# A change to a kernel

A Trainium2 kernel in Tile. Each change is traced through the code before it is run; then its result is given, and at the end why.

## The inputs

From the reference program:

~~~python
D_MODEL = 2048
BATCH = 1
SEQ = 256
DEPTH = 2
D_ATTN = D_MODEL
D_SSM = D_MODEL
D_MIX = D_ATTN + D_SSM
HEAD_DIM = 128
N_HEADS_ATTN = D_ATTN // HEAD_DIM
N_KV_GROUPS = 2
HEADS_PER_GROUP = N_HEADS_ATTN // N_KV_GROUPS
KV_WIDTH = N_KV_GROUPS * HEAD_DIM
CMP_BLOCK = 32
CMP_STRIDE = 16
CMP_RATIO = CMP_BLOCK // CMP_STRIDE
CMP_HIDDEN = 256
SLC_BLOCK = 64
N_SELECT = 16
WINDOW = 512
Q_BLOCK = 128
ROPE_THETA = 10000.0
NEG_INF = -1e30
SEL_FORCED = 1e4
SSM_HEAD_DIM = 64
N_HEADS_SSM = D_SSM // SSM_HEAD_DIM
N_SSM_GROUPS = 8
SSM_HEADS_PER_GROUP = N_HEADS_SSM // N_SSM_GROUPS
D_STATE = 128
CONV_WIDTH = 4
CONV_DIM = D_SSM + 2 * N_SSM_GROUPS * D_STATE
SSD_CHUNK = 256
PROJ_WIDTHS = (D_ATTN, KV_WIDTH, KV_WIDTH, KV_WIDTH, KV_WIDTH, KV_WIDTH, KV_WIDTH,
               3 * N_HEADS_ATTN, D_ATTN, CONV_DIM, N_HEADS_SSM, D_SSM)
D_PROJ = sum(PROJ_WIDTHS)
POS_OFFSET_MAX = 4096
kernel_name = "hymba_nsa_mamba2_hybrid"
_first_inputs = setup_inputs
~~~

The reference program's inputs, by name, type and shape:

~~~text
x: float32 [1, 256, 2048]
positions: int32 [1, 256]
norm_w: float32 [2, 2048]
w_in: float32 [2, 2048, 11856]
cmp_pe_k: float32 [2, 32, 128]
cmp_w1_k: float32 [2, 32, 128, 256]
cmp_w2_k: float32 [2, 256, 128]
cmp_pe_v: float32 [2, 32, 128]
cmp_w1_v: float32 [2, 32, 128, 256]
cmp_w2_v: float32 [2, 256, 128]
conv_w: float32 [2, 4, 4096]
conv_b: float32 [2, 4096]
dt_bias: float32 [2, 32]
a_log: float32 [2, 32]
d_skip: float32 [2, 32]
norm_attn_w: float32 [2, 2048]
norm_ssm_w: float32 [2, 2048]
w_out: float32 [2, 4096, 2048]
final_norm_w: float32 [2048]
~~~

## The kernel

This version passes the check below. Lines that stand in the diff are not repeated here, as marked.

~~~python
from contextlib import ExitStack
import numpy as np
import concourse.bacc as bacc
import concourse.bass as bass
import concourse.tile as tile
from concourse import mybir
from concourse._compat import with_exitstack
from concourse.bass_utils import run_bass_kernel_spmd
F32 = mybir.dt.float32
F32R = mybir.dt.float32r
I32 = mybir.dt.int32
AF = mybir.ActivationFunctionType
OP = mybir.AluOpType
SEQ, DM, DEPTH = 256, 2048, 2
NK = DM // 128
EPS = 1e-6
# ... lines 17 to 35 stand in the diff
def items():
    out = []
    n = 0
    for kind, i in coltiles():
        for hf in range(2):
            out.append(("p", kind, i, hf))
# ... lines 42 to 61 stand in the diff
    cnt = [0]
    def sb(shape, tag, dt=F32, bufs=1):
        cnt[0] += 1
        return pp.tile(shape, dt, tag=tag, name=f"{tag}_{cnt[0]}", bufs=bufs)
    def pst(tag, shape=(128, 512), bufs=1):
        cnt[0] += 1
        return qq.tile(list(shape), F32, tag=tag, name=f"p{tag}_{cnt[0]}", bufs=bufs)
    def act(out, in_, f=AF.Copy, **kw):
        ACT.activation(out, in_, f, **kw)
    def tt(out, a, b, op):
        DVE.tensor_tensor(out, a, b, op=op)
    def stt(out, a, s, b, op0, op1):
        DVE.scalar_tensor_tensor(out, a, s, b, op0=op0, op1=op1)
    def f(ap):
        return ap.bitcast(F32)
    def lo(out, full, hi):
        tt(out, full, f(hi), OP.subtract)
    def mm(out, lhsT, rhs, start, stop):
        PE.matmul(out, lhsT, rhs, start=start, stop=stop, skip_group_check=True)
    def mm3(out, ah, al, bh, bl, start, stop):
        mm(out, ah, bh, start, False)
        mm(out, ah, bl, False, False)
# ... lines 84 to 90 stand in the diff
            d = state["dma"]
            if d >= NR and (d - NR) not in consumed:
                return
# ... lines 94 to 111 stand in the diff
    nc.gpsimd.dma_start(cst, con)
    prm = sb([128, NP_], "par")
    nc.gpsimd.dma_start(prm, par[0])
    for c in range(1, 4):
        nc.gpsimd.dma_start(xT[:, 4 * c:4 * c + 4], xin[:, 4 * c:4 * c + 4])
    attn = sb([128, NK, SEQ], "att")
    reg = attn.rearrange("p a b -> p (a b)")
    posi = reg[:, 0:256].bitcast(I32)
    nc.gpsimd.dma_start(posi, bass.AP(tensor=pos.tensor, offset=pos.offset, ap=[[0, 128], [1, SEQ]]))
    pump_dma()
    ident = cst[:, C_ID:C_ID + 128]
    mk3 = cst[:, C_MK:C_MK + 384]
    ones = cst[:, C_MK + 128:C_MK + 256]
    tri = cst[:, C_MK:C_MK + 128]
    m2 = cst[:, C_M2:C_M2 + 256].rearrange("p (a b) -> p a b", a=2)
    cm = cst[:, C_CM:C_CM + 32].rearrange("p (a b) -> p a b", a=2)
    rv = cst[:, C_RV:C_RV + 1]
    i4 = cst[:, C_I4:C_I4 + 32]
    eps = sb([128, 1], "eps")
    DVE.memset(eps, EPS)
    sq = [None]
    cosT = sb([128, SEQ], "cos")
    sinT = sb([128, SEQ], "sin")
    def rope_tables():
        ang, n, r = (reg[:, 256 * j:256 * j + 256] for j in (1, 2, 3))
        DVE.tensor_copy(ang, posi)
        DVE.tensor_scalar(ang, ang, cst[:, C_IF:C_IF + 1], None, op0=OP.mult)
        MG = 12582912.0
        DVE.tensor_scalar(n, ang, float(np.float32(1 / (2 * np.pi))), MG, op0=OP.mult, op1=OP.add)
        DVE.tensor_scalar(n, n, -MG, None, op0=OP.add)
        rest = 2 * np.pi
        parts = []
        for bits in (7, 12, 12, 24):
            e = np.floor(np.log2(abs(rest)))
            q = 2.0 ** (e - bits + 1)
            c = np.round(rest / q) * q if bits < 24 else float(np.float32(rest))
            parts.append(float(c))
            rest -= c
        src = ang
        for c in parts:
            stt(r, n, -c, src, OP.mult, OP.add)
            src = r
        PI = float(np.nextafter(np.float32(np.pi), np.float32(0)))
        DVE.tensor_scalar(r, r, PI, -PI, op0=OP.min, op1=OP.max)
        act(sinT, r, AF.Sin)
        act(ang, r, AF.Sin, scale=0.5)
        tt(ang, ang, ang, OP.mult)
        DVE.tensor_scalar(cosT, ang, -2.0, 1.0, op0=OP.mult, op1=OP.add)
        DVE.tensor_scalar(sinT, sinT, cst[:, C_SG:C_SG + 1], None, op0=OP.mult)
    eR = sb([64, 32], "eR", F32R)
    act(eR, cst[0:64, C_E:C_E + 32])
# ... lines 163 to 176 stand in the diff
        mm(ps[:, :256], ones, sq_ap, True, True)
        yield
        v = sb([128, 256], "nv")
        y0 = sb([128, 256], "ny")
        act(v, ps[:, :256], AF.Identity, scale=1.0 / n, bias=eps)
# ... lines 182 to 191 stand in the diff
        if first:
# ... lines 193 to 206 stand in the diff
        for s in list(sides):
            try:
                next(s)
            except StopIteration:
                sides.remove(s)
    def after(fn):
        pending.append(fn)
    def evac(ps, dst):
# ... lines 215 to 228 stand in the diff
            for k in range(NK):
                sumsq(xT[:, k], k == 0)
# ... lines 231 to 244 stand in the diff
            ps = pst("t", bufs=2).rearrange("p (a b) -> p a b", a=4)
            for b in range(2):
                PE.transpose(ps[:, b, :], G[:, b * 128:b * 128 + 128], ident)
            yield
            W = [sb([128, 2, 32], f"gw{i}") for i in range(4)]
            x, e, z, q = W
            ea = sb([128, 32], "gea")
            tt(x, ps[:, 0:2, 64:96], prm[:, None, P_DTB:P_DTB + 32].to_broadcast([128, 2, 32]), OP.add)
            act(gates, ps[:, 0:2, 0:48], AF.Exp, scale=-1.0)
            stt(e, x, -1.0, x, OP.mult, OP.max)
            act(e, e, AF.Exp, scale=-1.0)
            act(ea, prm[:, P_AL:P_AL + 32], AF.Exp)
            yield
            DVE.tensor_scalar(gates, gates, 1.0, None, op0=OP.add)
            DVE.reciprocal(gates, gates)
            gv = gates.rearrange("p a (h b) -> p a h b", b=3)
            DVE.tensor_scalar(gv[:, 0, :, 0], gv[:, 0, :, 0], rv, None, op0=OP.mult)
            yield
            DVE.tensor_scalar(z, e, 2.0, None, op0=OP.add)
            DVE.reciprocal(z, z)
            tt(z, z, e, OP.mult)
            tt(e, z, z, OP.mult)
            DVE.tensor_scalar(q, e, 1.0 / 15, None, op0=OP.mult)
            for k in (13, 11, 9, 7, 5, 3):
                stt(q, q, 1.0 / k, e, OP.add, OP.mult)
            stt(q, q, 1.0, z, OP.add, OP.mult)
            DVE.tensor_scalar(q, q, 2.0, None, op0=OP.mult)
            stt(dts, x, 0.0, q, OP.max, OP.add)
            stt(z, dts, -1.0, ea[:, None, :].to_broadcast([128, 2, 32]), OP.mult, OP.mult)
            yield
            ps = pst("t", bufs=2)
            mm(ps[0:32, 0:256], z[:, 0, :], mk3[:, 0:256], True, False)
# ... lines 277 to 282 stand in the diff
            yield
            ps = pst("t", bufs=2)
            for b in range(2):
                PE.transpose(ps[:, b * 32:b * 32 + 32], cT[:, b * 128:b * 128 + 128], ident[0:32, 0:32])
            yield
# ... lines 288 to 299 stand in the diff
            mm(cb[:, 0:256], Bm[:, 0:128], Cm, True, True)
            mm(cb[:, 256:384], Bm[:, 128:256], Cm[:, 128:256], True, True)
            px = pst("t", bufs=2).rearrange("p (b c) -> p b c", b=2)
            for b in range(2):
                for c in range(2):
                    PE.transpose(px[:, b, c * 128:c * 128 + 128], CV[:, 2 + c, b * 128:b * 128 + 128], ident)
            yield
            cbm = reg[:, 1536:1920]
            tt(cbm, cb[:, :384], mk3, OP.mult)
            xdt = reg[:, 2048:2560].rearrange("p (b h c) -> p b h c", b=2, h=4)
            tt(xdt, px.rearrange("p b (h c) -> p b h c", h=4),
               dts[:, :, 4 * g:4 * g + 4, None].to_broadcast([128, 2, 4, 64]), OP.mult)
# ... lines 312 to 328 stand in the diff
                for j in range(2):
                    mm(py[64 * j:64 * j + 64, c], xdt[:, 0, 2 * c + j], E[:, 2 * c + j, 0:256], True, False)
                for j in range(2):
                    mm(py[64 * j:64 * j + 64, c, 128:256], xdt[:, 1, 2 * c + j], E[:, 2 * c + j, 256:384],
                       False, True)
            yield
            a = reg[:, 2560:3072].rearrange("p (c l) -> p c l", c=2)
            for c in range(2):
# ... lines 337 to 353 stand in the diff
                for r in range(2):
                    n = 16 - r
                    tt(U[:, r * 16:r * 16 + 16, g, 0:n], v[:, :, r:16],
                       pe[:, r * 16:r * 16 + 16, None].to_broadcast([128, 16, n]), OP.add)
        def cmp_side(kv, acc):
            s = sb([128, 256], "hv", bufs=2)
            act(s, acc[:, :256])
            yield
            ps = pst("t", bufs=2)
            for b in range(2):
                mm(ps[:, b * 32:b * 32 + 32], s[:, b * 128:b * 128 + 128], i4, True, True)
            yield
# ... lines 366 to 419 stand in the diff
            nm = sb([128, 2, 2, 3], "nm", bufs=2)
            sm = sb([128, 2, 2, 3], "sm", bufs=2)
# ... lines 422 to 432 stand in the diff
                return [s[:, 0:128], s[:, 128:256], s[:, 256:272],
                        s[:, 272:528].rearrange("p (a b) -> p a b", a=2),
                        s[:, 528:784].rearrange("p (a b) -> p a b", a=2), s[:, 784:800]]
            def ttr(o, i, m, acc):
                DVE.tensor_tensor_reduce(out=o, in0=i, in1=m, op0=OP.add, op1=OP.min, scale=SC,
                                         scalar=3e38, accum_out=acc)
            def masked(hh, s0, s1):
                v = views(hh)
                ins = [(s0[:, 0:128], m2[:, 1]), (s0[:, 128:256], m2[:, 1]), (s0[:, 256:272], cm[:, 0]),
                       (s1[:, :, 0:128], m2), (s1[:, :, 128:256], m2), (s1[:, 0, 256:272], cm[:, 1])]
                for j, (i, m) in enumerate(ins):
                    ttr(v[j], i, m, nm[:, hh, j // 3, j % 3:j % 3 + 1])
            def expo(hh):
                v = views(hh)
# ... lines 447 to 452 stand in the diff
            yield
            s = scores(1)
            expo(0)
            yield
            masked(1, *s)
            yield
            expo(1)
            yield
            DVE.reciprocal(sm, sm)
            gp = gates.rearrange("p a (h b) -> p h a b", b=3)[:, 2 * p:2 * p + 2]
            perm = (1, 2, 0)
            for j in range(3):
                tt(sm[:, :, :, j], sm[:, :, :, j], gp[:, :, :, perm[j]], OP.mult)
            w = S[:, :, 0:256].rearrange("p h (k c) -> p h k c", k=2)
            tt(w, w, sm[:, :, 0, 0:2, None].to_broadcast([128, 2, 2, 128]), OP.mult)
            w = S[:, :, 272:784].rearrange("p h (k c) -> p h k c", k=2)
            tt(w, w, sm[:, :, 1, 0:2, None].to_broadcast([128, 2, 2, 256]), OP.mult)
            for t, o in ((0, 256), (1, 784)):
                w = S[:, :, o:o + 16]
                tt(w, w, sm[:, :, t, 2:3].to_broadcast([128, 2, 16]), OP.mult)
            yield
            PH = sb([128, 1536], "B", F32R, bufs=2)
            PL = sb([128, 1536], "B", F32R, bufs=2)
            pts = []
            for k in range(2):
                pt = pst("t", bufs=2)
                for hh in range(2):
                    PE.transpose(pt[:, hh * 256:hh * 256 + 128], S[:, hh, 128 * k:128 * k + 128], ident)
                    PE.transpose(pt[:, hh * 256 + 128:hh * 256 + 256],
                                 S[:, hh, 272 + 256 * k:272 + 256 * k + 128], ident)
# ... lines 483 to 492 stand in the diff
                    PE.transpose(pt[:, k * 256 + hh * 128:k * 256 + hh * 128 + 128],
                                 S[:, hh, 400 + 256 * k:528 + 256 * k], ident)
            pk = pst("t", bufs=2)
            for hh in range(2):
                for t, o in ((0, 256), (1, 784)):
                    PE.transpose(pk[0:16, hh * 256 + 128 * t:hh * 256 + 128 * t + 128],
                                 S[:, hh, o:o + 16], ident)
# ... lines 500 to 509 stand in the diff
                vv = V[g][k]
                c = slice(512 * k, 512 * k + 512)
                mm3(o, vv[:, 0, 0], vv[:, 0, 1], PH[:, c], PL[:, c], k == 0, False)
            yield
            mm(o, VC[g], pcc, False, False)
            o2 = o.rearrange("p (h q) -> p h q", h=2)[:, :, 128:256]
            for k in range(2):
                vv = V[g][k]
                c = slice(1024 + 256 * k, 1280 + 256 * k)
                hv = PH[:, c].rearrange("p (h q) -> p h q", h=2)
                lv = PL[:, c].rearrange("p (h q) -> p h q", h=2)
# ... lines 521 to 527 stand in the diff
                POOL.tensor_tensor(sq[0], za[:, 0:256], za[:, 256:512], op=OP.add)
            else:
                for j in range(2):
                    POOL.tensor_tensor(sq[0], sq[0], za[:, 256 * j:256 * j + 256], op=OP.add)
            if p == 7:
# ... lines 533 to 546 stand in the diff
                evac(ps, G)
                sides.append(gd_side(G))
            elif kind in ("C", "B", "x"):
                g = i // 2 if kind == "x" else i
                if kind == "C":
                    if g % 2:
                        t = reg[:, 0:1536]
                    else:
                        t = sb([128, 1600], "A")[:, 0:1536]
                    C["CV"] = t.rearrange("p (a b) -> p a b", a=6)
                U = sb([128, 256], "hv", bufs=2)
                evac(ps, U)
                ct = {"C": 24 + i, "B": 16 + i, "x": i}[kind]
                s = {"C": 0, "B": 1, "x": 2 + i % 2}[kind]
                conv(U, C["CV"][:, s], ct)
            elif kind == "z":
                evac(ps, C["CV"][:, 4 + i % 2])
                if i % 2:
# ... lines 565 to 596 stand in the diff
            done = None
# ... lines 598 to 604 stand in the diff
                for m in range(4):
                    mm(acc[32 * m:32 * m + 32, 0:256], U[:, 4 * j + m], rw[:, m], j == 0, j == 7)
                consumed.add(i)
# ... lines 608 to 622 stand in the diff
            wh = hi_t[i].rearrange("p (k c) -> p k c", k=8)
            wl = lo_t[i].rearrange("p (k c) -> p k c", k=8)
# ... lines 625 to 637 stand in the diff
                else:
                    def fin(d=it[1], mode=it[3], ps=ps):
                        tt(xT[:, d], xT[:, d], ps[:, 0:256], OP.add)
                        tt(xT[:, d], xT[:, d], ps[:, 256:512], OP.add)
                        if mode:
                            sumsq(xT[:, d], d == 0)
                    after(fin)
        for fn in pending:
            fn()
        pending[:] = []
        while sides:
            tick()
        if L + 1 < DEPTH:
            prm_old = prm
            prm = sb([128, NP_], "par")
            nc.gpsimd.dma_start(prm, par[L + 1])
    res = []
    for _ in rms(sq[0], DM, res):
        pass
    out = attn
    for k in range(NK):
        stt(out[:, k], xT[:, k], prm[:, P_FN + k:P_FN + k + 1], res[0], OP.mult, OP.mult)
        if k % 4 == 3:
            nc.sync.dma_start(y[:, k - 3:k + 1], out[:, k - 3:k + 1])
def constants():
    c = np.zeros((128, NC_), np.float32)
    i = np.arange(128)
    tri = (i[:, None] <= i[None, :]).astype(np.float32)
    c[:, C_ID:C_ID + 128] = np.eye(128)
    c[:, C_MK:C_MK + 128] = tri
    c[:, C_MK + 128:C_MK + 256] = 1.0
    c[:, C_MK + 256:C_MK + 384] = tri
    c[:, C_M2 + 128:C_M2 + 256] = np.where(i[None, :] <= i[:, None], 0.0, NEG)
    for b in range(2):
        t = i + 128 * b
        n = np.arange(16)
        ok = (16 * n[None, :] + 31 <= t[:, None]) & (n[None, :] < 15)
        c[:, C_CM + 16 * b:C_CM + 16 * b + 16] = np.where(ok, 0.0, NEG)
    c[:, C_RV] = i >= 31
    for r in range(64):
        c[r, C_E + r % 32] = 1.0
    for r in range(128):
        c[r, C_I4 + r % 32] = 1.0
    c[:, C_IF] = np.tile((10000.0 ** (-np.arange(64, dtype=np.float64) / 64)).astype(np.float32), 2)
    c[:, C_SG] = np.where(i < 64, 1.0, -1.0)
    return c
def pack_weights(w_in, w1k, w1v, w_out):
    out = np.empty((DEPTH * NI, 128, 1024), np.float32)
    for l in range(DEPTH):
        wi = w_in[l].reshape(2, 8, 128, -1)
        wo = w_out[l].reshape(4, 8, 128, -1)
        for n, it in enumerate(ITEMS):
            dst = out[l * NI + n]
            if it[0] == "p":
                kind, i, hf = it[1:]
                d3 = dst.reshape(128, 8, 128)
                if kind == "gd":
                    d3[:] = 0.0
                    d3[:, :, 0:48] = wi[hf][:, :, O_GATE:O_GATE + 48].transpose(1, 0, 2)
                    d3[:, :, 64:96] = wi[hf][:, :, O_DT:O_DT + 32].transpose(1, 0, 2)
                else:
                    c = COL0[kind] + 128 * i
                    d3[:] = wi[hf][:, :, c:c + 128].transpose(1, 0, 2)
            elif it[0] == "w":
                w = (w1k, w1v)[it[1]][l]
                dst.reshape(128, 4, 256)[:] = w[4 * it[2]:4 * it[2] + 4].transpose(1, 0, 2)
            else:
                d, kq = it[1], it[2]
                dst.reshape(128, 8, 128)[:] = wo[kq][:, :, 128 * d:128 * d + 128].transpose(1, 0, 2)
# ... lines 707 to 713 stand in the diff
        q = p[l]
        q[:, P_NW:P_NW + 16] = cols(norm_w[l])
        q[:, P_CW:P_CW + 128] = conv_w[l].reshape(4, 32, 128).transpose(2, 1, 0).reshape(128, 128)
        q[:, P_CB:P_CB + 32] = cols(conv_b[l])
        q[:, P_DS:P_DS + 16] = cols(np.repeat(d_skip[l], 64))
        q[:, P_NA:P_NA + 16] = cols(norm_attn_w[l])
# ... lines 720 to 727 stand in the diff
    return p
def layout(x, positions, norm_w, w_in, cmp_pe_k, cmp_w1_k, cmp_w2_k, cmp_pe_v, cmp_w1_v, cmp_w2_v,
           conv_w, conv_b, dt_bias, a_log, d_skip, norm_attn_w, norm_ssm_w, w_out, final_norm_w):
    A = lambda v: np.asarray(v)
    return [
# ... lines 733 to 743 stand in the diff
    aps = [nc.dram_tensor(n, a.shape, mybir.dt.from_np(a.dtype), kind="ExternalInput").ap()
           for n, a in zip(_NAMES, arrays)]
    y = nc.dram_tensor("y", (128, NK, SEQ), F32, kind="ExternalOutput").ap()
    with tile.TileContext(nc) as tc:
        body(tc, *aps, y)
    if not nc.is_finalized():
        nc.finalize()
    r = run_bass_kernel_spmd(nc, [dict(zip(_NAMES, arrays))], core_ids=[0])
    out = np.asarray(r.results[0]["y"])
    return np.ascontiguousarray(out.transpose(2, 1, 0).reshape(1, SEQ, DM))
~~~

## The check

Each version is built for the chip and then run in the instruction-level simulator with its race detector on. The run must end, and the outputs must be finite and agree with the reference within bounds. A version can fail by a data race, a semaphore race, a deadlock, NaN or inf, wrong values, a read of memory that it has not written, or a refusal by the build. The simulator fills memory that was never written with NaN and refuses most reads of bytes that still belong to an earlier tile. Tile gives a tile its slot at its first write; tiles of one tag take their slots in the order in which the code first writes them, while other ready work may be reordered; a deadlock over slots is found when the kernel is built.

## Change 1, to the kernel above

~~~diff
--- before.py
+++ after.py
@@ -17,19 +17,20 @@
 NEG = -1e30
 O_Q, O_KC, O_VC, O_KS, O_VS, O_KW, O_VW = 0, 2048, 2304, 2560, 2816, 3072, 3328
 O_GATE, O_ZA, O_X, O_B, O_C, O_DT, O_ZS = 3584, 3632, 5680, 7728, 8752, 9776, 9808
-NX = 8
 P_NW, P_CW, P_CB, P_DS, P_NA, P_NS = 0, 16, 144, 176, 192, 208
-P_PE, P_W2, P_DTB, P_AL, P_FN, NP_ = 224, 288, 800, 832, 864, 880
+P_PE, P_DTB, P_AL, P_FN, NP_ = 224, 288, 320, 352, 368
 C_ID, C_MK, C_M2, C_CM, C_RV, C_E, C_I4, C_IF, C_SG, NC_ = 0, 128, 512, 768, 800, 801, 833, 865, 866, 867
 def coltiles():
     t = [("gd", 0)]
     for g in range(8):
         t += [("C", g), ("B", g), ("x", 2 * g), ("x", 2 * g + 1), ("z", 2 * g), ("z", 2 * g + 1)]
     t += [("kc", 0), ("kc", 1), ("vc", 0), ("vc", 1)]
-    for g in range(2):
-        t += [("ks", g), ("kw", g), ("vs", g), ("vw", g)]
+    t += [("ks", 0), ("kw", 0), ("ks", 1), ("kw", 1), ("q", 0), ("q", 1)]
+    t += [("vs", 0), ("vw", 0), ("vs", 1), ("vw", 1)]
     for p in range(8):
-        t += [("q", 2 * p), ("q", 2 * p + 1), ("za", 2 * p), ("za", 2 * p + 1)]
+        if p < 7:
+            t += [("q", 2 * p + 2), ("q", 2 * p + 3)]
+        t += [("za", 2 * p), ("za", 2 * p + 1)]
     return t
 COL0 = {"C": O_C, "B": O_B, "x": O_X, "z": O_ZS, "kc": O_KC, "vc": O_VC, "ks": O_KS,
         "kw": O_KW, "vs": O_VS, "vw": O_VW, "q": O_Q, "za": O_ZA}
@@ -42,20 +43,17 @@
             if kind in ("ks", "kw", "vs", "vw"):
                 out.append(("w", n // 8, n % 8, 0))
                 n += 1
-    for d in range(NX):
-        out += [("o", d, 2, 0), ("o", d, 3, 0)]
-    for d in range(NX):
-        out += [("o", d, 0, 1), ("o", d, 1, 1)]
-    for d in range(NX, NK):
-        out += [("o", d, kq, 2) for kq in (2, 3, 0, 1)]
+    for half in range(2):
+        for d in range(NK):
+            out += [("o", d, 2 - 2 * half, half), ("o", d, 3 - 2 * half, half)]
     return out
 ITEMS = items()
 NI = len(ITEMS)
 @with_exitstack
-def body(ctx: ExitStack, tc: tile.TileContext, wst, xin, pos, par, con, y, dbg=None):
+def body(ctx: ExitStack, tc: tile.TileContext, wst, xin, pos, w2, par, con, y):
     nc = tc.nc
     ACT, DVE, PE, POOL = nc.scalar, nc.vector, nc.tensor, nc.gpsimd
-    NR, LA, NH = 4, 2, 3
+    NR, NH, NL, LH, LL = 4, 4, 4, 2, 2
     pp = ctx.enter_context(tc.tile_pool(name="pp", bufs=1))
     qq = ctx.enter_context(tc.tile_pool(name="qq", bufs=1, space=bass.MemoryType.PSUM))
     ctx.enter_context(tc.manual_schedule())
@@ -84,7 +82,7 @@
         mm(out, al, bh, False, stop)
     wtot = DEPTH * NI
     raw, hi_t, lo_t = {}, {}, {}
-    state = {"dma": 0, "split": 0}
+    state = {"dma": 0, "hi": 0, "lo": 0}
     consumed = set()
     def pump_dma():
         while state["dma"] < wtot:
@@ -94,18 +92,21 @@
             raw[d] = sb([128, 1024], "wr", bufs=NR)
             nc.sync.dma_start(raw[d], wst[d])
             state["dma"] += 1
-    def split_to(j):
-        while state["split"] <= min(j, wtot - 1):
-            i = state["split"]
-            state["split"] += 1
-            if ITEMS[i % NI][0] == "w":
-                continue
-            hi_t[i] = sb([128, 1024], "wh", F32R, bufs=NH)
-            lo_t[i] = sb([128, 1024], "wl", F32R, bufs=NH)
-            act(hi_t[i], raw[i])
-            lo(lo_t[i], raw[i], hi_t[i])
-            consumed.add(i)
-            pump_dma()
+    def split(i):
+        while state["hi"] <= min(i + LH, wtot - 1):
+            j = state["hi"]
+            state["hi"] += 1
+            if ITEMS[j % NI][0] != "w":
+                hi_t[j] = sb([128, 1024], "wh", F32R, bufs=NH)
+                act(hi_t[j], raw[j])
+        while state["lo"] <= min(i + LL, wtot - 1):
+            j = state["lo"]
+            state["lo"] += 1
+            if ITEMS[j % NI][0] != "w":
+                lo_t[j] = sb([128, 1024], "wl", F32R, bufs=NL)
+                lo(lo_t[j], raw[j], hi_t[j])
+                consumed.add(j)
+                pump_dma()
     xT = sb([128, NK, SEQ], "xT")
     nc.gpsimd.dma_start(xT[:, 0:4], xin[:, 0:4])
     cst = sb([128, NC_], "con")
@@ -163,14 +164,13 @@
     KT = [sb([128, 2, 2, 272], f"KT{g}", F32R) for g in range(2)]
     V = [[sb([128, 2, 2, 128], f"V{g}{k}", F32R) for k in range(2)] for g in range(2)]
     VC = [sb([96, 128], f"VC{g}", F32R) for g in range(2)]
-    PC = [sb([96, 512], "PC", F32R)]
+    PC = [None]
     for t in KT:
         POOL.memset(f(t[:, :, 0, 256:272]), 0.0)
-    for t in VC + PC:
+    for t in VC:
         POOL.memset(f(t), 0.0)
     cs = sb([128, 2, 32], "cs")
     dts = sb([128, 2, 32], "dts")
-    cum2 = sb([64, SEQ], "cum2", F32R)
     gates = sb([128, 2, 48], "gates")
     def rms(sq_ap, n, res):
         ps = pst("t", bufs=2)
@@ -182,10 +182,9 @@
         act(y0, v, AF.Ln)
         act(y0, y0, AF.Exp, scale=-0.5)
         yield
-        t = sb([128, 256], "nt")
-        stt(t, v, -0.5, y0, OP.mult, OP.mult)
-        tt(t, t, y0, OP.mult)
-        stt(v, t, 1.5, y0, OP.add, OP.mult)
+        stt(v, v, -0.5, y0, OP.mult, OP.mult)
+        tt(v, v, y0, OP.mult)
+        stt(v, v, 1.5, y0, OP.add, OP.mult)
         res.append(v)
         yield
     def sumsq(x_ap, first):
@@ -193,14 +192,9 @@
             sq[0] = sb([128, 256], "SQ")
             act(sq[0], x_ap, AF.Square)
         else:
-            t = sb([128, 256], "sqt")
+            t = sb([128, 256], "ev")
             act(t, x_ap, AF.Square)
             POOL.tensor_tensor(sq[0], sq[0], t, op=OP.add)
-    def scaled(src, wcol, r, dst):
-        t = sb([128, 256], "hv", bufs=2)
-        stt(t, src, wcol, r, OP.mult, OP.mult)
-        act(dst[:, :256], t)
-        lo(dst[:, 256:], t, dst[:, :256])
     sides = []
     pending = []
     def tick():
@@ -215,14 +209,15 @@
         t = sb([128, 256], "ev")
         act(t, ps[:, 256:512])
         tt(dst, ps[:, :256], t, OP.add)
-    def rope(u, r, c, s):
+    def rope(u, c, s):
         n = u.shape[-1]
         t = sb([128, 256], "rt")
         t = t[:, :n] if len(u.shape) == 2 else t[:, :u.shape[1] * n].rearrange("p (a b) -> p a b", b=n)
         tt(t[0:64], u[64:128], s[64:128], OP.mult)
         tt(t[64:128], u[0:64], s[0:64], OP.mult)
-        tt(r, u, c, OP.mult)
-        tt(r, r, t, OP.add)
+        tt(u, u, c, OP.mult)
+        tt(u, u, t, OP.add)
+    rope_tables()
     for L in range(DEPTH):
         base = L * NI
         if L == 0:
@@ -231,14 +226,18 @@
         res = []
         for _ in rms(sq[0], DM, res):
             pass
-        split_to(base + LA - 1)
+        split(base - 1)
         h = []
         for k in range(NK):
             t = sb([128, 512], f"h{k}", F32R)
-            scaled(xT[:, k], prm[:, P_NW + k:P_NW + k + 1], res[0], t)
             h.append(t)
-        if L == 0:
-            rope_tables()
+            v = sb([128, 256], "hv", bufs=2)
+            stt(v, xT[:, k], prm[:, P_NW + k:P_NW + k + 1], res[0], OP.mult, OP.mult)
+            act(t[:, :256], v)
+            if k:
+                lo(h[k - 1][:, 256:], prev, h[k - 1][:, :256])
+            prev = v
+        lo(h[-1][:, 256:], prev, h[-1][:, :256])
         ms = [None] * NK
         C = {}
         def gd_side(G):
@@ -277,6 +276,7 @@
             mm(ps[0:32, 128:256], z[:, 1, :], tri, False, True)
             yield
             cT = sb([128, 256], "rt")[0:32]
+            cum2 = C["cum2"] = sb([96, 512], "PC", F32R)[0:64, 0:256]
             act(cum2[0:32], ps[0:32, :256])
             act(cT, ps[0:32, :256])
             lo(cum2[32:64], cT, cum2[0:32])
@@ -288,12 +288,13 @@
             DVE.tensor_copy(cs, ps[:, 0:64].rearrange("p (a b) -> p a b", a=2))
         def conv(U, dst, ct):
             w = prm[:, P_CW + 4 * ct:P_CW + 4 * ct + 4]
-            act(dst, U, AF.Identity, scale=w[:, 3:4], bias=prm[:, P_CB + ct:P_CB + ct + 1])
+            DVE.tensor_scalar(dst, U, w[:, 3:4], prm[:, P_CB + ct:P_CB + ct + 1], op0=OP.mult, op1=OP.add)
             for tap in (2, 1, 0):
                 s = 3 - tap
                 stt(dst[:, s:], U[:, :256 - s], w[:, tap:tap + 1], dst[:, s:], OP.mult, OP.add)
         def ssm_side(g, CV):
             act(CV, CV, AF.Silu)
+            yield
             yield
             cb = pst("b1")
             Bm, Cm = CV[:, 1], CV[:, 0]
@@ -312,17 +313,21 @@
             yield
             pc = pst("b2", (128, 1024)).rearrange("p (h l) -> p h l", h=4)
             for hh in range(4):
-                mm(pc[:, hh], eR[:, 4 * g + hh:4 * g + hh + 1].to_broadcast([64, 128]), cum2, True, True)
+                mm(pc[:, hh], eR[:, 4 * g + hh:4 * g + hh + 1].to_broadcast([64, 128]), C["cum2"], True, True)
             E = sb([128, 1536], "B", bufs=2).rearrange("p (h l) -> p h l", h=4)
             yield
             for hh in range(4):
                 c = 4 * g + hh
                 act(E[:, hh, 0:256], pc[:, hh], AF.Relu, scale=-1.0, bias=cs[:, 0, c:c + 1])
                 act(E[:, hh, 256:384], pc[:, hh, 128:256], AF.Relu, scale=-1.0, bias=cs[:, 1, c:c + 1])
+                if hh == 1:
+                    yield
             yield
             act(E, E, AF.Exp, scale=-1.0)
             yield
+            yield
             tt(E, E, cbm[:, None, :].to_broadcast([128, 4, 384]), OP.mult)
+            yield
             yield
             py = pst("o").rearrange("p (c l) -> p c l", c=2)
             for c in range(2):
@@ -337,17 +342,28 @@
                 stt(a[:, c], CV[:, 2 + c], prm[:, P_DS + 2 * g + c:P_DS + 2 * g + c + 1], py[:, c],
                     OP.mult, OP.add)
             tt(a, a, CV[:, 4:6], OP.mult)
+            yield
             s = reg[:, 3072:3584].rearrange("p (c l) -> p c l", c=2)
             act(s, a, AF.Square)
-            POOL.tensor_tensor(s[:, 0], s[:, 0], s[:, 1], op=OP.add)
+            yield
+            tt(s[:, 0], s[:, 0], s[:, 1], OP.add)
+            yield
             yield
             res = []
             yield from rms(s[:, 0], 256, res)
+            m = reg[:, 3584:4096].rearrange("p (c l) -> p c l", c=2)
+            for c in range(2):
+                k = 2 * g + c
+                stt(m[:, c], a[:, c], prm[:, P_NS + k:P_NS + k + 1], res[0], OP.mult, OP.mult)
+            yield
             for c in range(2):
                 k = 2 * g + c
                 ms[k] = sb([128, 512], f"s{k}", F32R)
-                scaled(a[:, c], prm[:, P_NS + k:P_NS + k + 1], res[0], ms[k])
-                yield
+                act(ms[k][:, :256], m[:, c])
+            yield
+            for c in range(2):
+                k = 2 * g + c
+                lo(ms[k][:, 256:], m[:, c], ms[k][:, :256])
         def build_U(kc, U, pe):
             for g in range(2):
                 v = kc[:, g].rearrange("p (c i) -> p i c", i=16)
@@ -366,54 +382,62 @@
             hd = sb([128, 2, 32], "hd")
             act(hd, ps[:, 0:64].rearrange("p (a b) -> p a b", a=2), AF.Silu)
             yield
-            w2 = prm[:, P_W2 + 256 * kv:P_W2 + 256 * kv + 256].rearrange("p (a b) -> p a b", a=2)
+            wc = C["w2"][:, 2 * kv:2 * kv + 2]
             ps = pst("t", bufs=2)
             if kv == 0:
                 for b in range(2):
-                    mm(ps[:, 0:32], w2[:, b], hd[:, b], b == 0, b == 1)
+                    mm(ps[:, 0:32], wc[:, b], hd[:, b], b == 0, b == 1)
                 yield
                 u = sb([128, 2, 16], "cu")
-                r = sb([128, 2, 16], "cr")
                 act(u, ps[:, 0:32].rearrange("p (a b) -> p a b", a=2))
                 bc = [t[:, None, 31::16].to_broadcast([128, 2, 15]) for t in (cosT, sinT)]
-                rope(u[:, :, 0:15], r[:, :, 0:15], bc[0], bc[1])
+                rope(u[:, :, 0:15], bc[0], bc[1])
+                yield
                 for g in range(2):
-                    act(KT[g][:, 0, 0, 256:271], r[:, g, 0:15])
-                    lo(KT[g][:, 1, 0, 256:271], r[:, g, 0:15], KT[g][:, 0, 0, 256:271])
+                    act(KT[g][:, 0, 0, 256:271], u[:, g, 0:15])
+                    lo(KT[g][:, 1, 0, 256:271], u[:, g, 0:15], KT[g][:, 0, 0, 256:271])
+                C["kcmp"] = 1
             else:
                 for g in range(2):
                     for b in range(2):
-                        mm(ps[0:16, g * 128:g * 128 + 128], hd[:, b, g * 16:g * 16 + 16], w2[:, b],
+                        mm(ps[0:16, g * 128:g * 128 + 128], hd[:, b, g * 16:g * 16 + 16], wc[:, b],
                            b == 0, b == 1)
                 yield
                 for g in range(2):
                     act(VC[g][0:16], ps[0:16, g * 128:g * 128 + 128])
                     act(VC[g][32:48], ps[0:16, g * 128:g * 128 + 128])
                     lo(VC[g][64:80], ps[0:16, g * 128:g * 128 + 128], VC[g][0:16])
+                C["vcmp"] = 1
         def k_side(u, g, b):
-            r = sb([128, 256], "hv", bufs=2)
-            rope(u, r, cosT, sinT)
-            yield
-            r = r.rearrange("p (a b) -> p a b", a=2)
+            yield
+            rope(u, cosT, sinT)
+            yield
+            u = u.rearrange("p (a b) -> p a b", a=2)
             c = slice(128 * b, 128 * b + 128)
-            act(KT[g][:, 0, :, c], r)
-            lo(KT[g][:, 1, :, c], r, KT[g][:, 0, :, c])
+            act(KT[g][:, 0, :, c], u)
+            yield
+            lo(KT[g][:, 1, :, c], u, KT[g][:, 0, :, c])
         def v_side(u, g, b):
+            yield
             ps = pst("t", bufs=2)
             for t in range(2):
                 PE.transpose(ps[:, t * 128:t * 128 + 128], u[:, t * 128:t * 128 + 128], ident)
             yield
             p3 = ps[:, 0:256].rearrange("p (a b) -> p a b", a=2)
             act(V[g][b][:, :, 0], p3)
+            yield
             lo(V[g][b][:, :, 1], p3, V[g][b][:, :, 0])
-        def q_side(u, Q):
-            r = sb([128, 256], "hv", bufs=2)
-            rope(u, r, cosT, sinT)
-            yield
-            act(Q[:, 0], r)
-            lo(Q[:, 1], r, Q[:, 0])
+        def q_side(u, Q, p):
+            yield
+            rope(u, cosT, sinT)
+            yield
+            act(Q[:, 0], u)
+            yield
+            lo(Q[:, 1], u, Q[:, 0])
+            if p is not None:
+                sides.append(att_side(p, (C["Q", 2 * p], C["Q", 2 * p + 1])))
         SC = -float(128 ** -0.5)
-        def att_side(p, Q, za):
+        def att_side(p, Q):
             g = p // 4
             kt = KT[g]
             S = sb([128, 2, 800], "A")
@@ -422,11 +446,11 @@
             def scores(hh):
                 s0 = pst("b1")
                 for i, (a, b) in enumerate(((0, 0), (0, 1), (1, 0))):
-                    mm(s0[:, :272], Q[:, hh, a, 0:128], kt[:, b, 0, :], i == 0, i == 2)
+                    mm(s0[:, :272], Q[hh][:, a, 0:128], kt[:, b, 0, :], i == 0, i == 2)
                 s1 = pst("b2", (128, 1024))
                 for i, (a, b) in enumerate(((0, 0), (0, 1), (1, 0))):
-                    mm(s1[:, 0:272], Q[:, hh, a, 128:256], kt[:, b, 0, :], i == 0, i == 2)
-                    mm(s1[:, 512:768], Q[:, hh, a, 128:256], kt[:, b, 1, 0:256], i == 0, i == 2)
+                    mm(s1[:, 0:272], Q[hh][:, a, 128:256], kt[:, b, 0, :], i == 0, i == 2)
+                    mm(s1[:, 512:768], Q[hh][:, a, 128:256], kt[:, b, 1, 0:256], i == 0, i == 2)
                 return s0, s1.rearrange("p (a b) -> p a b", a=2)
             def views(hh):
                 s = S[:, hh]
@@ -447,6 +471,8 @@
                 for j in range(6):
                     act(v[j], v[j], AF.Exp, scale=-1.0, bias=nm[:, hh, j // 3, j % 3:j % 3 + 1],
                         accum_out=sm[:, hh, j // 3, j % 3:j % 3 + 1])
+            while "kcmp" not in C:
+                yield
             s = scores(0)
             yield
             masked(0, *s)
@@ -483,10 +509,11 @@
                 pts.append(pt)
             yield
             for k in range(2):
+                act(PH[:, 512 * k:512 * k + 512], pts[k])
+            yield
+            for k in range(2):
                 c = slice(512 * k, 512 * k + 512)
-                act(PH[:, c], pts[k])
                 lo(PL[:, c], pts[k], PH[:, c])
-            yield
             pt = pst("t", bufs=2)
             for k in range(2):
                 for hh in range(2):
@@ -500,10 +527,13 @@
             yield
             c = slice(1024, 1536)
             act(PH[:, c], pt)
-            lo(PL[:, c], pt, PH[:, c])
             pcc = PC[0]
             act(pcc[0:16], pk[0:16])
             act(pcc[64:80], pk[0:16])
+            yield
+            lo(PL[:, c], pt, PH[:, c])
+            while "vcmp" not in C:
+                yield
             lo(pcc[32:48], pk[0:16], pcc[0:16])
             o = pst("o")
             for k in range(2):
@@ -521,7 +551,11 @@
                 mm3(o2, vv[:, 1, 0], vv[:, 1, 1], hv, lv, False, k == 1)
             yield
             a = reg[:, 512 * p:512 * p + 512]
+            while ("zs", p) not in C:
+                yield
+            za = C["za"]
             tt(a, o, za, OP.mult)
+            yield
             act(za, a, AF.Square)
             if p == 0:
                 sq[0] = sb([128, 256], "SQ")
@@ -533,14 +567,16 @@
                 yield
                 res = []
                 yield from rms(sq[0], DM, res)
-                for k in range(NK):
-                    ma[k] = sb([128, 512], f"h{k}", F32R)
-                    scaled(attn[:, k], prm[:, P_NA + k:P_NA + k + 1], res[0], ma[k])
-                    if k % 2 and k > 2:
-                        yield
+                for k in range(NK + 2):
+                    if k < NK:
+                        stt(attn[:, k], attn[:, k], prm[:, P_NA + k:P_NA + k + 1], res[0], OP.mult, OP.mult)
+                    if 0 < k <= NK:
+                        ma[k - 1] = sb([128, 512], f"h{k - 1}", F32R)
+                        act(ma[k - 1][:, :256], attn[:, k - 1])
+                    if k > 1:
+                        lo(ma[k - 2][:, 256:], attn[:, k - 2], ma[k - 2][:, :256])
+                    yield
         ma = [None] * NK
-        def start_att(p):
-            sides.append(att_side(p, C["Q"], C["za"]))
         def on_coltile(kind, i, ps):
             if kind == "gd":
                 G = sb([128, 256], "hv", bufs=2)
@@ -565,32 +601,42 @@
                     sides.append(ssm_side(i // 2, C["CV"]))
             elif kind in ("kc", "vc"):
                 if i == 0:
-                    C["kc"] = sb([128, 2, 256], "za", bufs=2)
+                    C["kc"] = sb([128, 2, 256], "za")
+                    if kind == "kc":
+                        PC[0] = sb([96, 512], "PC", F32R)
+                        POOL.memset(f(PC[0]), 0.0)
+                        X = sb([128, 1600], "A")
+                        C["U", 1] = X[:, 0:1024].rearrange("p (r g n) -> p r g n", r=32, g=2)
+                        C["w2"] = X[:, 1024:1536].rearrange("p (a b) -> p a b", a=4)
+                        nc.gpsimd.dma_start(C["w2"], w2[L])
+                        C["U", 0] = sb([128, 1536], "B", bufs=2)[:, 0:1024].rearrange(
+                            "p (r g n) -> p r g n", r=32, g=2)
                 evac(ps, C["kc"][:, i])
                 if i == 1:
                     kv = int(kind == "vc")
-                    U = sb([128, 32, 2, 16], "AQ"[1 - kv])
-                    C["U", kv] = U
+                    U = C["U", kv]
                     POOL.memset(U[:, 16:32, :, 15:16], 0.0)
                     build_U(C["kc"], U, prm[:, P_PE + 32 * kv:P_PE + 32 * kv + 32])
             elif kind in ("ks", "kw", "vs", "vw"):
-                u = sb([128, 256], "uu", bufs=2)
+                u = sb([128, 256], "uu", bufs=3)
                 evac(ps, u)
                 sides.append((k_side if kind[0] == "k" else v_side)(u, i, int(kind[1] == "w")))
             elif kind == "q":
-                u = sb([128, 256], "uu", bufs=2)
+                u = sb([128, 256], "uu", bufs=3)
                 evac(ps, u)
-                if i % 2 == 0:
-                    C["Q"] = sb([128, 2, 2, 256], "Q", F32R)
-                sides.append(q_side(u, C["Q"][:, i % 2]))
+                C["Q", i] = sb([128, 2, 256], "Q", F32R, bufs=2)
+                sides.append(q_side(u, C["Q", i], i // 2 if i % 2 else None))
             elif kind == "za":
                 if i % 2 == 0:
-                    C["za"] = sb([128, 512], "za", bufs=2)
-                    start_att(i // 2)
+                    C["za"] = sb([128, 512], "za")
                 z = C["za"]
                 evac(ps, z[:, 256 * (i % 2):256 * (i % 2) + 256])
                 if i % 2:
-                    act(z, z, AF.Silu)
+                    def zs(z=z, p=i // 2):
+                        yield
+                        act(z, z, AF.Silu)
+                        C["zs", p] = 1
+                    sides.append(zs())
         ps = None
         for n, it in enumerate(ITEMS):
             i = base + n
@@ -598,7 +644,7 @@
             if it[0] == "w":
                 kv, j = it[1], it[2]
                 if j == 0:
-                    C["acc"] = pst("b2", (128, 1024)) if kv == 0 else pst("b1")
+                    C["acc"] = pst("b2", (128, 1024)) if kv == 0 else pst("o")
                 acc = C["acc"]
                 U = C["U", kv].rearrange("p r g n -> p r (g n)")
                 rw = raw[i].rearrange("p (r c) -> p r c", r=4)
@@ -608,15 +654,14 @@
                 pump_dma()
                 if j == 7:
                     sides.append(cmp_side(kv, acc))
-                split_to(i + LA)
+                split(i)
                 continue
             if it[0] == "p":
                 first, last = it[3] == 0, it[3] == 1
                 src = h[8 * it[3]:8 * it[3] + 8]
             else:
-                d, kq, mode = it[1:]
-                first = kq == (0 if mode == 1 else 2)
-                last = kq == (3 if mode == 0 else 1)
+                d, kq = it[1:3]
+                first, last = kq % 2 == 0, kq % 2 == 1
                 src = ms[8 * kq - 16:8 * kq - 8] if kq >= 2 else ma[8 * kq:8 * kq + 8]
             if first:
                 ps = pst("pj", bufs=2)
@@ -625,13 +670,11 @@
             for k in range(8):
                 mm(ps, wh[:, k], src[k], first and k == 0, False)
                 mm(ps[:, 0:256], wl[:, k], src[k][:, 0:256], False, last and k == 7)
-            split_to(i + LA)
+            split(i)
             todo, pending[:] = list(pending), []
             for fn in todo:
                 fn()
             tick()
-            if it[0] == "o":
-                tick()
             if last:
                 if it[0] == "p":
                     after(lambda kind=it[1], j=it[2], ps=ps: on_coltile(kind, j, ps))
@@ -707,7 +750,7 @@
     return out
 def cols(v):
     return v.reshape(-1, 128).T
-def pack_params(norm_w, pe_k, w2_k, pe_v, w2_v, conv_w, conv_b, dt_bias, a_log, d_skip,
+def pack_params(norm_w, pe_k, pe_v, conv_w, conv_b, dt_bias, a_log, d_skip,
                 norm_attn_w, norm_ssm_w, final_norm_w):
     p = np.zeros((DEPTH, 128, NP_), np.float32)
     for l in range(DEPTH):
@@ -720,8 +763,6 @@
         q[:, P_NS:P_NS + 16] = cols(norm_ssm_w[l])
         q[:, P_PE:P_PE + 32] = pe_k[l].T
         q[:, P_PE + 32:P_PE + 64] = pe_v[l].T
-        for j, w in enumerate((w2_k, w2_v)):
-            q[:, P_W2 + 256 * j:P_W2 + 256 * j + 256] = w[l].reshape(2, 128, 128).transpose(1, 0, 2).reshape(128, 256)
         q[:, P_DTB:P_DTB + 32] = dt_bias[l][None, :]
         q[:, P_AL:P_AL + 32] = a_log[l][None, :]
         q[:, P_FN:P_FN + 16] = cols(final_norm_w)
@@ -733,11 +774,12 @@
         pack_weights(A(w_in), A(cmp_w1_k), A(cmp_w1_v), A(w_out)),
         np.ascontiguousarray(A(x)[0].T.reshape(NK, 128, SEQ).transpose(1, 0, 2)),
         np.ascontiguousarray(A(positions)[0]),
-        pack_params(A(norm_w), A(cmp_pe_k), A(cmp_w2_k), A(cmp_pe_v), A(cmp_w2_v), A(conv_w), A(conv_b),
+        np.ascontiguousarray(np.stack([A(cmp_w2_k), A(cmp_w2_v)], 1).reshape(DEPTH, 4, 128, 128).transpose(0, 2, 1, 3)),
+        pack_params(A(norm_w), A(cmp_pe_k), A(cmp_pe_v), A(conv_w), A(conv_b),
                     A(dt_bias), A(a_log), A(d_skip), A(norm_attn_w), A(norm_ssm_w), A(final_norm_w)),
         constants(),
     ]
-_NAMES = ("wst", "xin", "pos", "par", "con")
+_NAMES = ("wst", "xin", "pos", "w2", "par", "con")
 def kernel(**inputs):
     arrays = layout(**inputs)
     nc = bacc.Bacc("TRN2", target_bir_lowering=False, num_devices=1)
~~~

### Trace

1. Hunks in order.
- Constants: parameter columns for w2 go. `coltiles` moves `q 0, q 1` ahead of the four v tiles and each later q pair ahead of the previous za pair.
- `items`: output tiles come as two halves.
- `split` replaces `split_to`, with tags "wh" and "wl" at 4 slots each.
- `PC` and `cum2` share tag "PC". `rms`, `sumsq` and `rope` work in place or reuse "ev".
- `conv` moves to DVE. `ssm_side` gains yields, and its POOL add becomes a DVE add.
- `cmp_side` reads `C["w2"]` and sets `kcmp`, `vcmp`. The k, v and q sides gain yields, and `q_side` appends `att_side`.
- `att_side` gets gates on `kcmp`, `vcmp` and `zs`.
- `kc 0` allocates PC, an "A" tile `X` holding U1 and w2, and a "B" tile for U0. Tag "za" drops to 1 slot; "uu" has 3; "Q" becomes two single-head slots.
- `acc` for kv 1 moves to PSUM "o". One tick follows each p or o item. The host packs w2 as a separate input.

2. Weight ring. `split(base - 1)` makes hi and lo for items 0 and 1. At item i it makes item i+2, whose raw slot was requested once item i-2 was consumed (NR = 4). A "w" item is consumed by its own trip and calls `pump_dma()`. Item i+2 takes the "wh" slot of item i-2, whose matmuls precede it. Closed by `if d >= NR and (d - NR) not in consumed`.

3. Output sums: for "o", `first, last = kq % 2 == 0, kq % 2 == 1`. Half 0 issues kq 2, 3 and half 1 issues 0, 1, so each PSUM group opens and closes once per half, and xT gets both additions. `mode` is `it[3]`, equal to half, so sumsq runs in the second half only. Consistent.

4. w2 on the host: stack gives (DEPTH, 2, 256, 128), reshape gives (DEPTH, 4, 128, 128), transpose gives (DEPTH, 128, 4, 128). The slice `C["w2"][:, 2 * kv:2 * kv + 2]` picks the two 128-row blocks of that kv. Shapes agree, and `_NAMES` matches the body's argument order.

5. Does PC block cum2's readers? The on_coltile of z 15 runs in kc0's first half and appends the last `ssm_side`. The on_coltile of kc 0 runs two ticks later and does `POOL.memset(f(PC[0]), 0.0)`, while `ssm_side(7)` still has to read `C["cum2"]`. POOL then waits on PE. Does that PE work need POOL? The add inside `ssm_side` is now `tt(s[:, 0], s[:, 0], s[:, 1], OP.add)` on DVE, so nothing on the way to the cum2 matmuls goes through POOL. The wait ends.

6. Tag "B", two slots: U0's first write is at kc 1's on_coltile, in vc0's first half, ahead of E(7)'s first write one tick later. U0 takes E(5)'s slot and E(7) takes E(6)'s. E(6) is finished by work that does not need U0. No cycle there.

7. Tag "A". `X = sb([128, 1600], "A")` uses the default `bufs=1`, and `S = sb([128, 2, 800], "A")` shares that single slot. X holds U1, read by the "w" items of kv 1, and w2, read by both `cmp_side` runs. Question: is S first written after X's last reader in code order? Count ticks from the end of kw 1, where the kv 0 "w" item j = 7 appends `cmp_side(0)`. The 12-space indent of `if kind in ("ks", ...)` puts one "w" after each half, and "w" items skip the tick by `continue`.
- Ticks 1 to 4: q0h0, q0h1, q1h0, q1h1. 5, 6: vs0. 7, 8: vw0. 9, 10: vs1. 11, 12: vw1. 13 on: q2.
- `cmp_side(0)` over its printed yields: s at 1, the i4 matmuls at 2, hd at 3, w2 matmul at 4, rope at 5, `C["kcmp"] = 1` at 6.
- q 1's on_coltile runs in vs0h0, tick 5. `q_side`: yield at 5, rope at 6, act at 7, lo and `sides.append(att_side(...))` at 8. `tick` walks `list(sides)`, so att_side(0) starts at 9.
- At 9 `kcmp` is set, so the gate is open and `scores(0)` is issued. At 10 `masked(0, *s)` runs `ttr(v[j], ...)`, S's first write.

8. X's readers after tick 10: U1 is still read by kv 1's "w" items j = 5, 6, 7, after vs1h1, vw1h0 and vw1h1. `cmp_side(1)` is appended only after j = 7. It runs s at 13, the i4 matmuls at 14, hd at 15, and the matmuls over `C["w2"]` with `kv = 1` at 16. So S asks for the only slot of "A" six ticks before X's last read.

9. Can that wait end? On DVE, `masked(0)` waits for X's release. The lo splits behind it feed the matmuls `mm(ps[:, 0:256], wl[:, k], ...)` of vw 1, which stand on PE ahead of the "w" reads of U1. The body runs under `tc.manual_schedule()`, which keeps VectorE in the order of the code, so those splits never run in issue order. This is a cycle: masked(0), X's release, U1 reads on PE, earlier PE matmuls, lo on DVE behind masked(0).

10. Would reordering of ready work rescue it? Let the lo splits go ahead and all U1 reads finish. The w2 read at tick 16 writes a new tile of PSUM tag "t". At tick 15 att_side(0) already first-writes its two "t" tiles: scores(0) at 9, masked at 10, scores(1) with expo(0) at 11, masked(1) at 12, expo(1) at 13, scaling at 14, transposes of S at 15. Tiles of one tag are first written in code order, so the w2 result must come after those transposes. They need S, and S needs X released. The cycle closes again without DVE order. The `vcmp` gate sits after S's first write, so it does not help.

11. Remaining places. "Q": q 2 and q 3 fill slots after scores(1) at tick 11, in time. Moving `acc` of kv 1 to "o" keeps b1 and b2 free for scores, and att's own "o" follows `vcmp`. For "za", S's blockage comes first. `zs` is set by its own side. New DVE operands in `conv` are per-partition SBUF columns, which is legal.

12. Weighing: every other place traced closes. The single "A" slot holding U1 and w2 while att_side(0) first writes S gives a circular wait on the issue order and on the tag order alike, independent of data. Forecast: the build should find a deadlock over slots before any value is computed.

Verdict before the run: it deadlocks (chance of passing: 5 in 100).

### Result

The version deadlocked.

~~~text
DeadlockException: Deadlock detected!
Tile A_738_4057 (needed by I-4100, InstCustomDveAnt from kernel.py::461) is waiting for a slot of tag 'A' of pool 'pp' (bufs=1); all of that tag's slots are held by A_598_3292.
Tile wr_757_4164 (needed by I-4165, InstDMACopy from kernel.py::93) is waiting for a slot of tag 'wr' of pool 'pp' (bufs=4); all of that tag's slots are held by wr_743_4075, wr_744_4077, wr_748_4113, wr_749_4115.
Tile pb1_755_4142 (needed by I-4143, InstMatmult from kernel.py::78) is waiting for a slot of tag 'b1' of pool 'qq' (bufs=1); all of that tag's slots are held by pb1_741_4060.
If the tiles on a line above must be live at the same time, raise bufs= for their tag or give some of them another tag.
  line 789, in kernel: with tile.TileContext(nc) as tc:
~~~

## Trying a fix

Steps 7 to 9 found it: A_738_4057 is S, first written by `masked(0)`; A_598_3292 is `X`; pb1_755_4142 belongs to `scores(1)`; the `wr` wait follows. S must wait for U1, w2 must leave "A". Likewise `C["za"]` is replaced too early for pair 6.

~~~diff
--- before.py
+++ after.py
@@ -472,5 +472,5 @@
                     act(v[j], v[j], AF.Exp, scale=-1.0, bias=nm[:, hh, j // 3, j % 3:j % 3 + 1],
                         accum_out=sm[:, hh, j // 3, j % 3:j % 3 + 1])
-            while "kcmp" not in C:
+            while "kcmp" not in C or ("end", 1) not in C:
                 yield
             s = scores(0)
@@ -554,5 +554,5 @@
             while ("zs", p) not in C:
                 yield
-            za = C["za"]
+            za = C["za", p]
             tt(a, o, za, OP.mult)
             yield
@@ -608,8 +608,8 @@
                         X = sb([128, 1600], "A")
                         C["U", 1] = X[:, 0:1024].rearrange("p (r g n) -> p r g n", r=32, g=2)
-                        C["w2"] = X[:, 1024:1536].rearrange("p (a b) -> p a b", a=4)
+                        Y = sb([128, 1536], "B", bufs=2)
+                        C["w2"] = Y[:, 1024:1536].rearrange("p (a b) -> p a b", a=4)
                         nc.gpsimd.dma_start(C["w2"], w2[L])
-                        C["U", 0] = sb([128, 1536], "B", bufs=2)[:, 0:1024].rearrange(
-                            "p (r g n) -> p r g n", r=32, g=2)
+                        C["U", 0] = Y[:, 0:1024].rearrange("p (r g n) -> p r g n", r=32, g=2)
                 evac(ps, C["kc"][:, i])
                 if i == 1:
@@ -629,6 +629,9 @@
             elif kind == "za":
                 if i % 2 == 0:
-                    C["za"] = sb([128, 512], "za")
-                z = C["za"]
+                    if i == 14:
+                        C["za", 7] = sb([128, 512], "Q", bufs=2)
+                    else:
+                        C["za", i // 2] = sb([128, 512], "za")
+                z = C["za", i // 2]
                 evac(ps, z[:, 256 * (i % 2):256 * (i % 2) + 256])
                 if i % 2:
@@ -654,4 +657,5 @@
                 pump_dma()
                 if j == 7:
+                    C["end", kv] = 1
                     sides.append(cmp_side(kv, acc))
                 split(i)
~~~

U1's last read precedes tick 13, where `scores(0)` now starts; S is written at 14 and last read at 21, before `att_side(1)` writes at 22. w2 leaves "B" at 16, before PH at 20. Pair 7 of za arrives at 71, before pair 6 is used at 73, so it takes the slot of Q 14, free after 69. No tag grows. The main risk is an unprinted reader or order; passing is likely. Chance of passing: 82 in 100.

The patched version passed the check.

The run confirms that the deadlock is gone; the patched version was not run on a chip. The patch cures the fault. It gives up the overlap of `att_side(0)` with the last "w" items of kv 1. "w2 must leave" is too strong: what is needed is that w2's last read does not wait for S, and a gate on `vcmp` would give that too. By the same count it starts `scores(0)` at 18. S is then read until 26 while `att_side(1)` writes its own at 22, and pair 0 of za is used at 30 while pair 1 arrives at 27, so both tags would need a further mend. That way was not run. No run tested the "za" hunks alone, so they are not proven.

## Why change 1 failed

The rule comes from the message and the stated slot rule: a tile's first write waits until a slot of its tag is free, so with one slot every reader of the old tile has to be able to run without that write. In the earlier kernel U1 also used "A", but q followed every "w" item and w2 lay in `prm`.

On a chip. The build stops while the instructions are being ordered, so no program exists and nothing reaches a chip.

The trace in hindsight. The forecast was right. Step 8 decided it: S is first written at tick 10, while X is read until tick 16; both numbers recount.

Step 9, "feed the matmuls ... of vw 1", is too wide. The first half's `lo` is issued by vs1h1's `split(i)`, before that trip's tick; only the second half's `lo` stands behind masked(0), so that edge blocks only j = 7. The b1 edge, which holds j = 6 and 7, was missed.

Step 2, "Item i+2 takes the "wh" slot of item i-2", fails where p and "w" items alternate: there it is i-6, harmlessly.

Step 11, "For "za", S's blockage comes first", stops short. By the same tick count, za 14's on_coltile replaces `C["za"]` at tick 71, and att_side(6) reads the name at 73. Step 12's "every other place traced closes" therefore does not cover "za". No run showed this by itself.

Step 10's reordering case was not run.

To carry over. When work is moved earlier in a kernel whose tag has no free slot, list every reader of the tile still holding the slot. A reader issued after the new tile's first write must not wait for that write, through data, through another slot or through the queue order of any engine. The reads of `cum2` issued after the memset of `PC` (step 5) meet this; the reads of X did not.
